# A change to a kernel

A Trainium2 kernel in Tile. Each change is traced through the code before it is run; then its result is given, and at the end why.

## The inputs

From the reference program:

~~~python
D_MODEL = 2048
BATCH = 1
SEQ = 256
DEPTH = 1
EPS = 1e-6
ROPE_THETA = 500000.0
HEAD_DIM = 128
ROPE_DIM = HEAD_DIM // 4
GDN_HEADS = 8
GDN_DK = HEAD_DIM
GDN_DV = HEAD_DIM
GDN_CONV = 4
GDN_CHUNK = 64
NSA_HEADS = 16
NSA_GROUPS = 2
NSA_HPG = NSA_HEADS // NSA_GROUPS
NSA_DK = HEAD_DIM
CMP_LEN = 32
CMP_STRIDE = 16
CMP_HIDDEN = 256
SLC_LEN = 64
SLC_TOPK = 16
WIN = 512
NSA_QBLOCK = 64
PEER_HEADS = 8
PEER_NKEYS = 128
PEER_EXPERTS = PEER_NKEYS * PEER_NKEYS
PEER_QDIM = 256
PEER_TOPK = 16
PEER_TOKBLOCK = 128
GDN_QK_W = GDN_HEADS * GDN_DK
GDN_V_W = GDN_HEADS * GDN_DV
NSA_Q_W = NSA_HEADS * NSA_DK
NSA_KV_W = NSA_GROUPS * NSA_DK
IN_WIDTHS = (GDN_QK_W, GDN_QK_W, GDN_V_W, GDN_V_W, GDN_HEADS, GDN_HEADS,
             NSA_Q_W, NSA_KV_W, NSA_KV_W, NSA_KV_W, NSA_KV_W, NSA_KV_W, NSA_KV_W, 3 * NSA_HEADS,
             D_MODEL, D_MODEL)
D_IN = 2 * GDN_QK_W + 2 * GDN_V_W + 2 * GDN_HEADS + NSA_Q_W + 6 * NSA_KV_W + 3 * NSA_HEADS + 2 * D_MODEL
NEG = -1e30
~~~

The reference program's inputs, by name, type and shape:

~~~text
x: float32 [1, 256, 2048]
c: float32 [1, 2048]
positions: int32 [1, 256]
ada_w: float32 [1, 2048, 12288]
ada_b: float32 [1, 12288]
norm1_w: float32 [1, 2048]
norm2_w: float32 [1, 2048]
w_in: float32 [1, 2048, 11840]
gdn_conv_w: float32 [1, 4, 3072]
gdn_A_log: float32 [1, 8]
gdn_dt_bias: float32 [1, 8]
gdn_norm_w: float32 [1, 128]
cmp_pos_k: float32 [1, 32, 128]
cmp_w1_k: float32 [1, 4096, 256]
cmp_w2_k: float32 [1, 256, 128]
cmp_pos_v: float32 [1, 32, 128]
cmp_w1_v: float32 [1, 4096, 256]
cmp_w2_v: float32 [1, 256, 128]
w_branch_gdn: float32 [1, 1024, 2048]
w_branch_nsa: float32 [1, 2048, 2048]
w_out: float32 [1, 2048, 2048]
peer_wq: float32 [1, 2048, 2048]
peer_keys1: float32 [1, 8, 128, 128]
peer_keys2: float32 [1, 8, 128, 128]
peer_u: float32 [1, 16384, 2048]
peer_v: float32 [1, 16384, 2048]
final_norm_w: float32 [2048]
~~~

## The kernel

This version passes the check below. Parts that the changes do not touch are left out, as marked.

~~~python
from contextlib import ExitStack
import numpy as np
import concourse.bass as bass
from concourse import mybir
F32 = mybir.dt.float32
F32R = mybir.dt.float32r
BF = mybir.dt.bfloat16
I32 = mybir.dt.int32
U32 = mybir.dt.uint32
AF = mybir.ActivationFunctionType
OP = mybir.AluOpType
AX = mybir.AxisListType
# ... lines 13 to 20 left out
NHN = 16
# ... lines 22 to 54 left out
    same = ch[:, None] == ch[None, :]
    parts = []
    def add(name, a):
        a = np.asarray(a, np.float32).reshape(128, -1)
        _CONSTS[name] = (sum(p.shape[1] for p in parts), a.shape[1])
        parts.append(a)
# ... lines 61 to 77 left out
    for tb in range(2):
# ... lines 79 to 120 left out
    w = i["peer_wq"][0]
    d["wq"] = np.concatenate([_ktiled(w[:, :512], 512), w[:, 512:].reshape(2, 8, 128, 12, 128)
                              .transpose(3, 0, 2, 1, 4).reshape(-1)])
    d["keys"] = f(np.stack([i["peer_keys1"][0], i["peer_keys2"][0]]).transpose(3, 0, 1, 2).reshape(128, 2048))
    d["u"] = f(i["peer_u"][0].reshape(128, 128, 2, 8, 128).transpose(1, 2, 4, 3, 0).reshape(-1))
    d["v"] = f(i["peer_v"][0].reshape(128, 128, 2, 1024).transpose(2, 1, 0, 3).reshape(-1))
    d["fnw"] = f(i["final_norm_w"].reshape(D))
    return d
def flat(ap, off, *dims):
    return bass.AP(tensor=ap.tensor, offset=ap.offset + off, ap=[list(x) for x in dims])
FLY = 4
NMIX = 2
AHEAD = 2
NMORE = 6
PACE = 4.5
PACE2 = 3.3
G2PACE = 4.4
RPACE = 2.0
NSPL = 5
# ... lines 140 to 147 stand in the diff
WO = [(512 * j, 512) for j in range(4)]
SLICES = [(0, 1), (1, 1)] + [(2 * i, 2) for i in range(1, 8)]
PART = "ma0 mb0 ma1 mb1 ma2".split()
ORDER = "vcvs h1 h2 h3 h4 h5 h6 h7 ma0 mb0 kskw vw ma1 mb2 mb1 ma2".split()
CMP_AT = "h2 h3 h4 h5 h6 h7 kskw vw".split()
COVER_N = [["ma3"], ["mb3", "wg0"], ["wg1", "wg2"], ["wg3"]]
class Stop(Exception):
    pass
class Times:
    TABLES = {AF.Silu: 1, AF.Sigmoid: 2, AF.Exp: 3, AF.Sqrt: 4, AF.Ln: 5, AF.Sin: 6, AF.Gelu_apprx_tanh: 7}
    def __init__(self):
        self.free = dict.fromkeys([*"PVSGQD", "DQ"], 0.0)
        self.by, self.ready, self.used = {}, {}, {}
        self.slots, self.array = {}, []
        self.mark, self.table = 0.0, 0
    def tile(self, key, bufs, t):
        old = self.slots.setdefault(key, [])
        n = t.tensor.name
        self.ready[n] = self.used[n] = self.used.get(old[-bufs], 0.0) if len(old) >= bufs else 0.0
        old.append(n)
    def cost(self, e, op, out, ins, kw):
        n = out.free_size()
        if op == "dma_start":
            return 1.0 if e == "G" else 0.06
        if e == "P":
# ... lines 173 to 183 left out
        if e == "G":
# ... lines 185 to 187 left out
    def beside(self, lhsT, out):
        r, c = lhsT.start_partition(), out.start_partition()
        new = r, r + lhsT.partition_size(), c, c + out.partition_size()
        if self.array and all(new[1] <= o[0] or o[1] <= new[0] or new[3] <= o[2] or o[3] <= new[2] for o in self.array):
            self.array.append(new)
            return True
        self.array = [new]
# ... lines 195 to 197 left out
    def note(self, e, op, args, kw):
# ... lines 199 to 202 left out
        start = self.free[e]
        for a in ins:
            n = a.tensor.name
            by = self.by.get(n)
            start = max(start, self.ready.get(n, 0.0)
                        + (0.0 if by == e else 0.26 if e == "P" else 0.2 if by == "P" else 0.13))
# ... lines 209 to 215 left out
        end = start + c
        self.free[e] = end
        if op == "dma_start":
            size = outs[0].nbytes() if callable(outs[0].nbytes) else outs[0].nbytes
            d = "DQ" if e == "Q" else "D"
            self.free[d] = max(self.free[d], end) + size / 360e3
            end = self.free[d] + 2.0
        for a in aps + outs:
            n = a.tensor.name
            self.used[n] = max(self.used.get(n, 0.0), end)
        for a in outs:
            self.ready[a.tensor.name], self.by[a.tensor.name] = end, e
        self.mark = max(self.mark, end)
class Timed:
    def __init__(self, engine, e, times):
        self.engine, self.e, self.times = engine, e, times
    def __getattr__(self, op):
        f = getattr(self.engine, op)
        def g(*args, **kw):
            r = f(*args, **kw)
            self.times.note(self.e, op, args, kw)
            return r
        return g
class TimedPool:
    def __init__(self, pool, name, bufs, times):
        self.pool, self.name, self.bufs, self.times = pool, name, bufs, times
    def tile(self, shape, dtype, name, tag=None, bufs=None):
        kw = {}
        if tag is not None:
            kw["tag"] = tag
        if bufs is not None:
            kw["bufs"] = bufs
        t = self.pool.tile(shape, dtype, name=name, **kw)
        self.times.tile((self.name, tag or name), bufs or self.bufs, t)
        return t
class Background:
    def __init__(self, times, cap, fill, pace):
        self.times, self.cap, self.queue, self.active = times, cap, [], []
        self.fill, self.pace, self.next_fill = fill, pace, 0.0
    def now(self):
        return self.times.free["P"]
    def add(self, gen):
        self.queue.append(gen)
    def step(self):
        while len(self.active) < self.cap and self.queue:
            self.active.append([self.queue.pop(0), 0.0])
        for task in list(self.active):
            if task[1] > self.now():
                continue
            self.times.mark = 0.0
            try:
                v = next(task[0])
                task[1] = -v if v and v < 0 else max(self.times.mark + LAG, v or 0.0)
# ... lines 269 to 273 left out
    def until(self, test):
        n = 0
        while not test():
# ... lines 277 to 279 left out
            if not test():
                t = min((task[1] for task in self.active), default=0.0)
                self.times.free["P"] = max(t, self.now() + 0.1)
# ... lines 283 to 291 left out
    def give(self, k=1):
        self.n += k
class Lanes:
    def __init__(self, n):
        self.free = list(range(n))
    def take(self):
        while not self.free:
            yield
        return self.free.pop(0)
    def give(self, i):
        self.free.append(i)
# ... lines 303 to 316 left out
def _build(nc, tc, A, out, stacks, dump, at, stop_at):
    times = Times()
    V, S, G, PE, SP = (Timed(e, n, times) for e, n in (
        (nc.vector, "V"), (nc.scalar, "S"), (nc.gpsimd, "G"), (nc.tensor, "P"), (nc.sync, "Q")))
    def stack():
        stacks.append(ExitStack())
        return stacks[-1]
    def pool(st, name, bufs=1, space=None, side=None):
        kw = {}
        if space is not None:
            kw["space"] = space
        if side is not None:
            kw["side"] = side
        return TimedPool(st.enter_context(tc.tile_pool(name=name, bufs=bufs, reuse_waits="tile", **kw)), name, bufs, times)
    LEFT, RIGHT = "left", "right"
    top = stack()
    cst = pool(top, "cst", side=LEFT)
    pss = pool(top, "pss", 8, PSUM)
    dram = pool(top, "dram", 1, DRAM)
    def ps():
        return pss.tile([128, 512], F32, name="ps")
    def act(out, in_, func, bias=0.0, scale=1.0, **kw):
        return S.activation(out, in_, func, bias=bias, scale=scale, **kw)
    def acc2():
        t0=times.free["P"]
        bg.until(lambda: banks.n > 1)
        if times.free["P"]>t0+0.05: print('acc2',round(t0,1),'->',round(times.free["P"],1))
        banks.n -= 2
        return [ps(), ps()]
    bg = Background(times, 8, lambda: "first" in done and next(ada_gen, None), lambda: PACE2 if "o7" in done else PACE)
    done = set()
    banks = Tokens(6)
    def wait_for(what):
        while what not in done:
            yield
    def need(*what):
        t0=times.free["P"]
        bg.until(lambda: all(w in done for w in what))
        if times.free["P"]>t0+0.05: print('need',what[:3],round(t0,1),'->',round(times.free["P"],1))
    class Stream:
        def __init__(self, jobs, nraw, nsplit, more=None, nmore=0, until=0):
            self.st = stack()
            self.raws = pool(self.st, "raws", nraw, side=LEFT)
            self.his = pool(self.st, "his", nsplit, side=LEFT)
            self.los = pool(self.st, "los", nsplit, side=LEFT)
            self.jobs, self.nraw, self.nsplit = jobs, nraw, nsplit
            self.pieces = [(i, hf) for i, j in enumerate(jobs) for hf in range(j[3] or 1)]
            self.raw, self.where, self.ready = [], [], []
            self.got = 0
            self.room, self.open_raw = [(self.raws, nraw), (more, nmore)], [0, 0]
            self.until = until
            self.open_cut = 0
            self.held = False
            self.hold = False
        def load(self):
            while len(self.raw) < len(self.jobs):
                early = len(self.raw) < self.until
                which = [i for i in ((1, 0) if early else (0,)) if self.open_raw[i] < self.room[i][1]]
                if not which:
                    break
                src, off, n, _, *stride = self.jobs[len(self.raw)]
# ... lines 378 to 382 left out
        def advance(self, busy):
            self.load()
            while len(self.ready) < len(self.pieces):
                i, hf = self.pieces[len(self.ready)]
# ... lines 387 to 395 left out
                r = self.raw[i][:, hf * n:(hf + 1) * n]
# ... lines 397 to 402 left out
                if hf == cuts - 1:
# ... lines 404 to 416 left out
        def close(self):
            assert self.got == len(self.pieces)
            self.st.close()
# ... lines 420 to 507 left out
    G.dma_start(ccom, A["consts"][:, :c_com])
# ... lines 509 to 512 left out
    def dense(accs, lhi, llo, w, ks, first, last, name=None, ready=None):
        for k in ks:
            if ready:
                need(ready(k))
            h, l = stream.get()
            hs, ls = h[:, :w], l[:, :w]
            for tb in range(2):
                a = accs[tb][:, :w]
                PE.matmul(a, lhi(k, tb), hs, start=k == first, stop=False)
                PE.matmul(a, lhi(k, tb), ls, start=False, stop=False)
                PE.matmul(a, llo(k, tb), hs, start=False, stop=k == last)
# ... lines 524 to 526 left out
    def dense_all(n, lhi, llo, nk, w=512, ready=None):
        a = acc2()
# ... lines 529 to 537 left out
        sb = sbp.tile([128, 512], F32, name="adas", bufs=2)
# ... lines 539 to 555 left out
    def ada_late(parts, crow, acol, row, room):
# ... lines 557 to 566 left out
        for i, part in enumerate(parts):
# ... lines 568 to 580 left out
            if part in (G1, G2):
# ... lines 582 to 585 left out
                G.dma_start(flat(modr, D if part == G2 else 0, (128, 16), (1, 128)), row)
            done.add(part)
# ... lines 588 to 590 left out
                       lambda m: sbp.tile([128, 512], F32, name="adas", bufs=2))
    def ada_until(*parts):
        def test():
            return all(part in done for part in parts)
        while not test():
            next(ada_gen, None)
            bg.step()
            times.free["P"] += 0.5
# ... lines 599 to 603 left out
    for tb in range(2):
# ... lines 605 to 607 left out
    G.dma_start(adabT, A["ada_bT"])
    G.dma_start(n1T, A["n1T"])
    G.dma_start(n2T, A["n2T"])
# ... lines 611 to 629 left out
    c0, h0 = acc2(), acc2()
# ... lines 631 to 659 left out
    for tb in range(2):
        x_norm(tb)
    for tb in range(2):
# ... lines 663 to 670 left out
    for step in order:
        if step == "ada":
            next(u_gen, None)
            continue
        sl, n, ks = step
        if n == "c0" and sl < len(SLICES) - 1:
            u_gen = ada_front(sl + 1)
        if n in PART:
            a = acc2()
            dense(a, lhs(hhi), lhs(hlo), 512, ks, ks[0], ks[-1])
            for tb in range(2):
                if sl == 0:
                    (S.copy if tb else V.tensor_copy)(pt[n][:, tb, :], a[tb])
                else:
                    V.tensor_tensor(pt[n][:, tb, :], pt[n][:, tb, :], a[tb], OP.add)
            banks.give(2)
            if sl == len(SLICES) - 2:
                G.dma_start(partd[PART.index(n)], pt[n])
        else:
            dense(c0 if n == "c0" else h0, lhs(hhi), lhs(hlo), WIN_AT[n][1], ks, 0, 15)
    st_x.close()
    st_m.close()
    done.add("first"); print("first", round(times.free["P"],1))
    G.dma_start(crowd, crow[0:1, :])
    def oT(t):
        return lambda k, tb: t[:, k, tb * 128:(tb + 1) * 128]
    def proj(n):
        return dense_all(n, lhs(hhi), lhs(hlo), KT, WIN_AT[n][1])
    st_o = stack()
    oaT = pool(st_o, "oaT", side=RIGHT)
    oah = oaT.tile([128, NHG, T], F32R, name="oah")
    oal = oaT.tile([128, NHG, T], F32R, name="oal")
    rp = pool(st_f, "rp", side=LEFT)
    st_g = stack()
    pg = pool(st_g, "pg", side=RIGHT)
    sig = per.tile([128, 2, 64], F32, name="sig")
    gates = per.tile([128, 2, NHN, 3], F32, name="gates")
    gnw = per.tile([128, 1], F32, name="gnw")
    convw = per.tile([128, 3, 8, 4], F32, name="convw")
    rc = per.tile([128, 2, 32], F32, name="rc")
    rs = per.tile([128, 2, 32], F32, name="rs")
    gg = per.tile([128, 2, 8], F32, name="gg")
    Gc = per.tile([128, 2, 8], F32, name="Gc")
    nGc = per.tile([128, 2, 8], F32, name="nGc")
    gam = per.tile([128, 2, 8], F32, name="gam")
    bgm = per.tile([128, 2, 8], F32, name="bgm")
    ekd = per.tile([128, 2, 8], F32, name="ekd")
    ekn = per.tile([128, 2, 2, 8], F32, name="ekn")
    ge = per.tile([128, 4, 8], F32, name="ge")
    kcT = per.tile([128, 2, 2, T], F32, name="kcT")
    beta = sig[:, :, 8:16]
    E = pg.tile([128, 8, 2, 64], F32, name="E")
    halves = (slice(0, 64), slice(64, 128))
    def pre_task():
        ab = E[:, 0]
        for tb in range(2):
            V.tensor_copy(ab[:, tb, :], c0[tb][:, :64])
        banks.give()
        posi = per.tile([128, 2], I32, name="posi")
        posf = per.tile([128, 2], F32, name="posf")
        dtb = per.tile([128, 8], F32, name="dtb")
        alog = per.tile([128, 8], F32, name="alog")
        G.dma_start(posi, A["pos"])
        G.dma_start(dtb, flat(A["dtb"], 0, (0, 128), (1, 8)))
# ... lines 735 to 740 stand in the diff
            V.tensor_scalar(gates[:, tb, :, 0], gates[:, tb, :, 0], C("cmpv")[:, tb:tb + 1], None, op0=OP.mult)
        yield
        V.tensor_copy(posf, posi)
        ang, rn = (E[:, 1, i].rearrange("p (b s n) -> p b s n", b=2, s=2) for i in range(2))
        TWO_PI = 6.283185307179586
        P1, P2, P3 = 6.28125, 0.0019340515136718750, 1.2556659146e-06
        for tb in range(2):
            for s in range(2):
                V.tensor_scalar(ang[:, tb, s, :], C("inv"), posf[:, tb:tb + 1], None, op0=OP.mult)
        V.tensor_scalar(rn, ang, 1.0 / TWO_PI, None, op0=OP.mult)
        V.tensor_scalar(rn[:, :, 0, :], rn[:, :, 0, :], 0.25, None, op0=OP.add)
        V.tensor_scalar(rn, rn, 12582912.0, None, op0=OP.add)
        V.tensor_scalar(rn, rn, 12582912.0, None, op0=OP.subtract)
        yield
        for cpart in (P1, P2, P3):
            V.scalar_tensor_tensor(ang, rn, -cpart, ang, op0=OP.mult, op1=OP.add)
        V.tensor_scalar(ang[:, :, 0, :], ang[:, :, 0, :], TWO_PI / 4, None, op0=OP.add)
        PI32 = 3.1415925
        V.tensor_scalar(ang, ang, PI32, -PI32, op0=OP.min, op1=OP.max)
# ... lines 760 to 764 left out
        done.add("rope")
# ... lines 766 to 787 left out
        for tb in range(2):
            PE.matmul(p[:, 8 * tb:8 * tb + 8], C("tri"), gg[:, tb, :], start=True, stop=True)
            PE.matmul(p[:, 16 + 8 * tb:24 + 8 * tb], C("same"), gg[:, tb, :], start=True, stop=True)
            for hf in range(2):
                o = 32 + 8 * (2 * tb + hf)
                PE.matmul(p[:, o:o + 8], C(f"ind{hf}"), gg[:, tb, :], start=True, stop=True)
# ... lines 794 to 797 left out
        for hf in range(2):
            V.tensor_scalar(ekn[:, :, hf], ekd, C(f"ind{hf}")[:, 0:1], None, op0=OP.mult)
# ... lines 800 to 802 left out
        for h0 in (0, 4):
            yield from banks.take()
# ... lines 805 to 817 left out
        done.add("pre")
# ... lines 819 to 830 left out
    def kv_rot(a, o, dst, free):
        rts = []
        for tb in range(2):
            r = rp.tile([128, 2, 128], F32, name="kv_t", bufs=3)
            S.copy(r, a[tb][:, o:o + 256].rearrange("p (g d) -> p g d", g=2))
            rts.append(r)
        banks.give(free)
        yield from wait_for("rope")
        yield
        for tb in range(2):
            rope(rts[tb], rts[tb], tb, 2)
        yield
        yield from banks.take()
        p = ps()
        for tb in range(2):
            transpose_to(p[:, tb * 256:(tb + 1) * 256], rts[tb], 2)
        yield
        V.tensor_copy(dst.rearrange("p g (b t) -> p b g t", b=2), p.rearrange("p (b g t) -> p b g t", b=2, g=2))
        banks.give()
    tk_in, tk_nz, tk_cv, tk_o1, tk_end = Tokens(2), Tokens(FLY + 1), Tokens(2), Tokens(NO1), Tokens(1)
    solving = {}
    gsq = pg.tile([128, 128], F32, name="gsq")
# ... lines 853 to 860 stand in the diff
    def gdn_head(h, a):
        yield from tk_in.take()
        yield from tk_nz.take()
        qkv = pg.tile([128, 2, 384], F32, name="qkv", bufs=2)
        nz = pg.tile([128, 2, 128], F32, name="nz", bufs=FLY + 1)
        for tb in range(2):
            (V.tensor_copy if tb else S.copy)(qkv[:, tb, :], a[tb][:, :384])
            act(nz[:, tb, :], a[tb][:, 384:512], AF.Silu)
        banks.give(2)
        yield from wait_for("pre")
        if h >= FLY:
            yield from wait_for(f"o{h - FLY}")
        yield from tk_cv.take()
        yield
        cv = pg.tile([128, 3, T], F32, name="cv", bufs=FLY)
        for i in range(3):
            p = ps()
            for tb in range(2):
                PE.transpose(p[:, tb * 128:(tb + 1) * 128], qkv[:, tb, i * 128:(i + 1) * 128], ident)
# ... lines 880 to 889 left out
        yield from banks.take()
        pA = ps()
        pqk = pA.rearrange("p (b w d) -> p b w d", b=2, w=2)
        for tb in range(2):
            for w in range(2):
                PE.transpose(pqk[:, tb, w], cv[:, w, tb * 128:(tb + 1) * 128], ident)
        yield
        sc = pg.tile([128, 6, 2], F32, name="gsc", bufs=FLY)
        for w in range(2):
            for tb in range(2):
                act(gsq, pqk[:, tb, w], AF.Square, accum_out=sc[:, w, tb:tb + 1])
        act(sc[:, 0:2, :], sc[:, 0:2, :], AF.Sqrt, bias=epst)
        yield
        V.reciprocal(sc[:, 0:2, :], sc[:, 0:2, :])
        V.tensor_scalar(sc[:, 0, :], sc[:, 0, :], SCALE, None, op0=OP.mult)
        V.tensor_tensor(sc[:, 2, :], sc[:, 1, :], sc[:, 1, :], OP.mult)
        V.tensor_tensor(sc[:, 3, :], beta[:, :, h], sc[:, 1, :], OP.mult)
        V.tensor_tensor(sc[:, 4, :], beta[:, :, h], sc[:, 2, :], OP.mult)
        V.tensor_tensor(sc[:, 5, :], bgm[:, :, h], sc[:, 2, :], OP.mult)
        yield
        p = ps()
        pv = p[:, 0:256].rearrange("p (b d) -> p b d", b=2)
        for tb in range(2):
# ... lines 913 to 922 stand in the diff
        tk_cv.give()
        yield
        lane = h % LANES
        if h >= LANES:
            yield from wait_for(f"solved{h // LANES - 1}")
        QKm = pg.tile([128, 2, 2, 64], F32, name="QKm", bufs=FLY)
        solving[h] = solve(h, lane, cv, sc, kb, vb, QKm)
        left = [solving[i] for i in range(h - lane, h - lane + LANES) if i in solving]
        if len(left) == LANES:
            while left:
                left = [s for s in left if next(s, s) is not s]
                if left:
                    yield
            done.add(f"solved{h // LANES}")
        else:
            yield from wait_for(f"solved{h // LANES}")
        yield
        WT, U = kb, vb
        st = None
        yield from tk_o1.take()
        yield from banks.take()
        o1 = pg.tile([128, 2, 128], F32, name="o1", bufs=NO1)
        G.memset(o1[0:64, 0, :], 0.0)
        po = ps()
        pov = po[:, 0:256].rearrange("p (b d) -> p b d", b=2)
        for n in range(4):
            tb, hf = n // 2, n % 2
            r = slice(64 * hf, 64 * hf + 64)
            if n:
                p = ps()
                PE.matmul(p[:, 0:128], WT[:, tb, :], st, start=True, stop=True)
                PE.matmul(p[:, 128:256], cv[:, 0, 128 * tb:128 * tb + 128], st, start=True, stop=True)
                V.tensor_tensor(U[r, tb, :], U[r, tb, :], p[r, 0:128], OP.subtract)
                act(o1[r, tb, :], p[r, 128:256], AF.Copy, scale=gam[r, tb, h:h + 1])
                yield
            if n < 3:
                p = ps()
                PE.matmul(p[:, 0:128], kd[:, n, :], U[:, tb, :], start=True, stop=True)
                new = pg.tile([128, 128], F32, name="st", bufs=4)
                if n:
                    V.scalar_tensor_tensor(new, st, ge[:, n, h:h + 1], p[:, 0:128], op0=OP.mult, op1=OP.add)
                else:
                    V.tensor_copy(new, p[:, 0:128])
                st = new
            if hf:
                PE.matmul(pov[:, tb], QKm[:, tb].rearrange("p c i -> p (c i)"), U[:, tb, :], start=True, stop=True)
            yield
        yield from tk_end.take()
        so = pg.tile([128, 4], F32, name="so", bufs=3)
        V.tensor_tensor(o1, o1, pov, OP.add)
        banks.give()
        yield
        o2 = pg.tile([128, 2, 128], F32, name="o2", bufs=1)
        for tb in range(2):
            act(o2[:, tb, :], o1[:, tb, :], AF.Square, scale=sc[:, 0, tb:tb + 1], accum_out=so[:, tb:tb + 1])
        act(so[:, 2:4], so[:, 0:2], AF.Sqrt, bias=epst, scale=1.0 / 128)
        yield
        V.reciprocal(so[:, 2:4], so[:, 2:4])
        V.tensor_tensor(so[:, 2:4], so[:, 2:4], sc[:, 0, :], OP.mult)
        for tb in range(2):
            V.scalar_tensor_tensor(o2[:, tb, :], o1[:, tb, :], so[:, 2 + tb:3 + tb], nz[:, tb, :],
                                   op0=OP.mult, op1=OP.mult)
        tk_nz.give()
        tk_o1.give()
        yield
        p = ps()
        pv = transpose_to(p, o2, 2).rearrange("p b t -> p (b t)")
        act(oah[:, h, :], pv, AF.Copy, scale=gnw)
        V.scalar_tensor_tensor(oal[:, h, :], pv, gnw, oah[:, h, :], op0=OP.mult, op1=OP.subtract)
        tk_end.give()
        done.add(f"o{h}"); print(f"o{h}", round(times.free["P"],1))
    def solve(h, lane, cv, sc, kb, vb, QKm):
        p2 = ps()
        pqk = p2[:, 0:256].rearrange("p (b a t) -> p b a t", b=2, a=2)
        for tb in range(2):
            for r in halves:
                ts_ = slice(tb * 128 + r.start, tb * 128 + r.stop)
                PE.matmul(pqk[r, tb], cv[:, 1, ts_], cv[:, 0:2, ts_], start=True, stop=True)
        L = pg.tile([128, 2, 64], F32, name=f"L{lane}")
        for tb in range(2):
            V.scalar_tensor_tensor(L[:, tb, :], pqk[:, tb, 1], sc[:, 4, tb:tb + 1], E[:, h, tb, :],
                                   op0=OP.mult, op1=OP.mult)
        for tb in range(2):
            V.tensor_tensor(Em, E[:, h, tb, None, :].to_broadcast([128, 2, 64]), inclTd, OP.mult)
# ... lines 1007 to 1013 stand in the diff
        yield
        XY = pg.tile([128, 2, 2, 64], F32, name=f"XY{lane}")
        V.tensor_tensor(XY[:, :, 0], C("identc")[:, None, :].to_broadcast([128, 2, 64]), Cl, OP.subtract)
        Cl = level(1)
        yield
        p = ps()
        pt_ = p[:, 0:128].rearrange("p (b t) -> p b t", b=2)
        for tb in range(2):
            chunkwise(pt_[:, tb], XY[:, tb, 0], C("identc"))
        S.copy(XY[:, :, 1], pt_)
        yield
        for l in range(1, 6):
            p = ps()
            pn1 = p[:, 0:128].rearrange("p (b t) -> p b t", b=2)
            for tb in range(2):
                chunkwise(pn1[:, tb], Cl[:, tb], XY[:, tb, 1])
            N1 = pg.tile([128, 2, 64], F32, name=f"N1{lane}")
            S.copy(N1, pn1)
            if l < 5:
                Cl = level(l + 1)
# ... lines 1034 to 1042 left out
            else:
                Y = Yd[lane]
# ... lines 1045 to 1049 left out
        for tb in range(2):
# ... lines 1051 to 1056 left out
    def kc_task():
        yield from kv_rot(c0, 64, kcT[:, 0], 1)
        done.add("kc")
# ... lines 1060 to 1063 left out
    def vcvs_task(a):
        vt = []
        for tb in range(2):
# ... lines 1067 to 1073 left out
        for tb in range(2):
            transpose_to(p[:, tb * 256:(tb + 1) * 256], vt[tb], 2)
        S.copy(kcT[:, 1].rearrange("p g (b t) -> p b g t", b=2), p.rearrange("p (b g t) -> p b g t", b=2, g=2))
        yield from wait_for("kc")
# ... lines 1078 to 1081 left out
        done.add("vc")
    def kskw_task(a):
        for w in range(2):
            yield from kv_rot(a, 256 * w, kT[:, :, w, :], 2 * w)
        done.add("k")
    def vw_task(a):
        for tb in range(2):
            V.tensor_copy(vsw[:, tb, 1], a[tb][:, 0:256].rearrange("p (g d) -> p g d", g=2))
        banks.give(2)
        done.add("vw")
# ... lines 1092 to 1094 left out
    def cover(n):
# ... lines 1096 to 1098 left out
        at = mixd[2 * int(n[2]) + (n[1] == "b")]
        if n[0] == "w":
            G.dma_start(t, at)
            a = dense_all(n, oT(oah), oT(oal), 8)
        elif n in PART:
            G.dma_start(t, partd[PART.index(n)])
            a = acc2()
# ... lines 1106 to 1110 left out
        for tb in range(2):
# ... lines 1112 to 1124 left out
    G.memset(vcm, 0.0)
# ... lines 1126 to 1129 left out
    G.dma_start(cpos, A["cposT"].rearrange("p (a l) -> p a l", a=2))
    G.dma_start(cw2, A["cw2"].rearrange("p (a b d) -> p a b d", a=2, b=2))
    blocks = [pb.tile([128, 4, 2, 16], F32, name=f"blocks{i}") for i in range(3)]
    for b in blocks:
        G.memset(b[:, :, :, 15], 0.0)
# ... lines 1135 to 1141 left out
    def cmp_task():
        need("vc")
# ... lines 1144 to 1159 left out
        bg.add(cmp_end(hs))
        yield
    def cmp_end(hs):
        yield times.ready[hs.tensor.name] + LAG
        p = ps()
        for hb in range(2):
            for w in range(2):
                o, a = 64 * hb + 32 * w, 256 * w + 128 * hb
                PE.matmul(p[:, o:o + 32], hs[:, a:a + 128], C("selc"), start=True, stop=True)
        ht = pb.tile([128, 2, 2, 2, 16], F32, name="ht_c")
        act(ht, p[:, 0:128].rearrange("p (b w g n) -> p b w g n", b=2, w=2, g=2), AF.Gelu_apprx_tanh)
        yield
        p = ps()
        for hb in range(2):
            PE.matmul(p[:, 0:32], cw2[:, 0, hb, :], ht[:, hb, 0].rearrange("p g n -> p (g n)"),
                      start=hb == 0, stop=hb == 1)
        for g in range(2):
            for hb in range(2):
                PE.matmul(p[0:16, 128 + 128 * g:256 + 128 * g], ht[:, hb, 1, g], cw2[:, 1, hb, :],
                          start=hb == 0, stop=hb == 1)
        V.tensor_copy(kcm, p[:, 0:32].rearrange("p (g n) -> p g n", g=2))
        V.tensor_copy(vcm[0:16], p[0:16, 128:384].rearrange("p (g d) -> p g d", g=2))
        done.add("cmp"); print("cmp", round(times.free["P"],1))
    cmp_gen = cmp_task()
    kv_tasks = dict(vcvs=vcvs_task, kskw=kskw_task, vw=vw_task)
    for n in ORDER:
        if n[0] == "m":
            cover(n)
            continue
        a = proj(n)
        bg.add(kv_tasks[n](a) if n in kv_tasks else gdn_head(int(n[1:]), a))
    nq = proj("nq0")
    need("cmp", "k", "vw", *[f"o{h}" for h in range(NHG)])
    st_b.close()
    st_g.close()
    dump("oah", oah)
    dump("oal", oal)
    dump("kT", kT)
    dump("vsw", vsw)
    obT = pool(st_o, "obT", side=RIGHT)
    obh = obT.tile([128, NHN, T], F32R, name="obh")
    obl = obT.tile([128, NHN, T], F32R, name="obl")
    st_n = stack()
    pn = pool(st_n, "pn", side=RIGHT)
    identb = per.tile([128, 128], BF, name="identb")
# ... lines 1205 to 1208 left out
    for tb in range(2):
        V.tensor_copy(cmpmb[:, tb, :], C(f"cmpm{tb}"))
    def q_task(j, a):
        qs = []
        for tb in range(2):
# ... lines 1214 to 1219 left out
        for tb in range(2):
# ... lines 1221 to 1223 left out
        for tb in range(2):
# ... lines 1225 to 1228 left out
        yield from wait_for("cmp")
# ... lines 1230 to 1233 left out
    for t in PTcs:
        G.memset(t, 0.0)
    def head_task(h, q):
        g = h // 8
        yield from tk_h.take()
        yield from banks.take(2)
# ... lines 1240 to 1247 left out
        for tb in range(2):
# ... lines 1249 to 1264 left out
        for tb in range(2):
# ... lines 1266 to 1271 left out
        V.tensor_tensor(sm, sm, gates[:, :, h, :], OP.mult)
        for w in range(2):
            V.tensor_scalar(P0[:, w, :], P0[:, w, :], sm[:, 0, 1 + w:2 + w], None, op0=OP.mult)
        for tb in range(2):
# ... lines 1276 to 1279 left out
        lane = yield from pts.take()
        PTc = PTcs[lane]
        yield from tk_t.take()
# ... lines 1283 to 1286 left out
            PE.transpose(pA[:, w * 256:w * 256 + 128], P0[:, w, :], ident)
            PE.transpose(pA[:, w * 256 + 128:w * 256 + 256], P1[:, w, 0:128], ident)
        S.copy(PT0, pA.rearrange("p (w t) -> p w t", w=2))
        for w in range(2):
            PE.transpose(pB[:, w * 128:(w + 1) * 128], P1[:, w, 128:256], ident)
        for tb in range(2):
            PE.transpose(pB[0:15, 256 + tb * 128:384 + tb * 128], Pc[:, tb, 0:15], ident)
        V.tensor_copy(PT1, pB[:, 0:256].rearrange("p (w t) -> p w t", w=2))
        V.tensor_copy(PTc[0:15, :], pB[0:15, 256:512])
        tk_h.give()
        yield
        tk_t.give()
        p = ps()
        po = p[:, 0:T]
        PE.matmul(po, vcm[:, g, :], PTc, start=True, stop=False)
        for w in range(2):
            PE.matmul(po, vsw[:, 0, w, g], PT0[:, w, :], start=False, stop=False)
        for w in range(2):
            PE.matmul(po[:, 128:256], vsw[:, 1, w, g], PT1[:, w, :], start=False, stop=w == 1)
        S.copy(obh[:, h, :], po)
        V.tensor_tensor(obl[:, h, :], po, obh[:, h, :], OP.subtract)
        pts.give(lane)
        done.add(f"b{h}"); print(f"b{h}", round(times.free["P"],1))
    for j in range(4):
        bg.add(q_task(j, proj(f"nq{j}") if j else nq))
        for n in COVER_N[j]:
            cover(n)
    pn0 = dense_all("wn0", oT(obh), oT(obl), 16, ready=lambda k: f"b{k}")
    bg.drain()
    dump("obh", obh)
    dump("obl", obl)
    st_n.close()
    st_f.close()
    st_y = stack()
    yTp = pool(st_y, "yT", side=LEFT)
    yh = yTp.tile([128, KT, T], F32R, name="yh")
    yl = yTp.tile([128, KT, T], F32R, name="yl")
    st_w = stack()
    yw = pool(st_w, "yw", side=RIGHT)
    def to_lhs(p, hi, lo):
        S.copy(hi, p)
        V.tensor_tensor(lo, p, hi, OP.subtract)
    def y_task(j, y):
        yield times.ready[y.tensor.name] + LAG
        for tb in range(2):
# ... lines 1332 to 1335 left out
        done.add(f"y{j}")
    def mix_load(j):
        sa = yw.tile([128, 2, 512], F32, name="sa", bufs=2)
        sb = yw.tile([128, 2, 512], F32, name="sb", bufs=2)
        G.dma_start(sa, mixd[2 * j])
        G.dma_start(sb, mixd[2 * j + 1])
# ... lines 1342 to 1348 left out
        for tb in range(2):
# ... lines 1350 to 1365 left out
    G.dma_start(g1b, flat(modr, 0, (0, 128), (1, D)))
# ... lines 1367 to 1369 left out
    def x1_part(tb, j, c, a, xr):
# ... lines 1371 to 1374 left out
        G.dma_start(x1d[tb, :, c], x1[:, tb, c])
# ... lines 1376 to 1381 left out
    def xr_load(j):
        o, w = WO[j]
        xr = xp.tile([128, 2, 512], F32, name="xr", bufs=2)
        G.dma_start(xr[:, :, :w], A["x"][:, :, o:o + w].rearrange("b p d -> p b d"))
        return xr
    xrs = [xr_load(0)]
    for j, (o, w) in enumerate(WO):
# ... lines 1389 to 1396 left out
        else:
            act(r1, ss1[:, :, 0], AF.Sqrt)
            po = acc2()
            dense(po, oT(yh), oT(yl), w, range(16 - NLAST), 0, 15)
            last = [stream.get() for _ in range(NLAST)]
            for tb in range(2):
                for i, (h, l) in enumerate(last):
# ... lines 1404 to 1426 left out
    def h2_pairs(k2s):
        new = [ps() for _ in k2s]
        for tb in range(2):
            for k2, p in zip(k2s, new):
# ... lines 1431 to 1434 left out
        return new
# ... lines 1436 to 1479 left out
    G.dma_start(keys.rearrange("p w h k -> p (w h k)"), A["keys"])
# ... lines 1481 to 1492 left out
    gate = tmp(256)
# ... lines 1494 to 1505 left out
    def route_task():
        for h in range(8):
            yield from wait_for(f"qh{h}")
# ... lines 1509 to 1536 left out
        for tb in range(2):
# ... lines 1538 to 1544 left out
                    V.tensor_tensor(eq, eq, iif[:, tb, w, hs_, None, :].to_broadcast([128, 4, 16, 16]), OP.mult)
                    yield bg.now() + RPACE
                    V.tensor_reduce(eidx[:, w, tb, :].rearrange("p (h s) -> p h s", h=8)[:, hs_], eq, axis=AX.X,
                                    op=OP.add)
                    yield bg.now() + RPACE
        for tb in range(2):
            V.tensor_tensor(gw[:, tb], scv[:, tb], scv[:, tb, :, 0:1].to_broadcast([128, 8, 16]), OP.subtract)
        yield bg.now() + RPACE
        act(gw, gw, AF.Exp)
        yield bg.now() + RPACE
        sm = vv[:, 0, 0, :, 0:2].rearrange("p h b -> p b h")
        V.tensor_reduce(sm, gw, axis=AX.X, op=OP.add)
        V.reciprocal(sm, sm)
        V.tensor_tensor(gw, gw, sm[:, :, :, None].to_broadcast([128, 2, 8, 16]), OP.mult)
        yield bg.now() + RPACE
        for dst, src in zip((*ij, gate), (eidx[:, 0], eidx[:, 1], gw.rearrange("p b h s -> p b (h s)"))):
            S.copy(dst, transpose_to(ps(), src, 2).rearrange("p b t -> p (b t)"))
            yield bg.now() + RPACE
        for n in range(3):
            V.tensor_copy(gs[n], gate)
            if n < 2:
                V.tensor_tensor(gate, gate, gs[n], OP.subtract)
        done.add("gate"); print("gate", round(times.free["P"],1))
    def stat256(p, h, l, k0, n):
        for k in range(n):
            kk = k0 + k
            w, wl_ = h[:, k * 128:(k + 1) * 128], l[:, k * 128:(k + 1) * 128]
            a, b = h2h[kk // 4][:, kk % 4, :], h2l[kk // 4][:, kk % 4, :]
            PE.matmul(p, w, a, start=kk == 0, stop=False)
            PE.matmul(p, w, b, start=False, stop=False)
            PE.matmul(p, wl_, a, start=False, stop=kk == 15)
            bg.step()
    bg.add(route_task())
    for ct in range(16):
        if ct < 4:
            S.copy(qhs[ct], q4[ct][:, :T])
        else:
            p = ps()
            for i in range(4):
                h, l = stream.get()
                stat256(p[:, :T], h, l, 4 * i, 4)
            S.copy(qhs[ct], p[:, :T])
        if ct % 2:
            done.add(f"qh{ct // 2}")
    j_there, t_there = 0, 0
    def gate_task():
        nonlocal t_there
        nt = 4
        yield from wait_for("gate")
# ... lines 1594 to 1600 left out
        def make(t0):
            oi = ep.tile([128, 128, nt], BF, name="oi", bufs=2)
            ow = ep.tile([128, 3, 128, nt], BF, name="ow", bufs=2)
            over = lambda a: a[:, None, t0:t0 + nt].to_broadcast([128, 128, nt])
# ... lines 1605 to 1609 left out
            ones[t0] = oi, ow
        def products(t0):
            oi, ow = ones.pop(t0)
# ... lines 1613 to 1616 left out
            sums[t0] = p
        def put(t0):
            nonlocal t_there
            pv = sums.pop(t0).rearrange("p (t j) -> p j t", t=nt)
            for q, (a, b) in enumerate(((0, JA), (JA, 128))):
                m = min(max(j_there, a), b)
                x = act_by[q][:, :, t0:t0 + nt]
                if m > a:
                    V.tensor_tensor(x[:, :m - a], x[:, :m - a], pv[:, a:m], OP.mult)
                if m < b:
                    S.copy(x[:, m - a:], pv[:, m:b])
            t_there = t0 + nt
        yield from make(0)
        yield pause()
        for t0 in range(0, T, nt):
            if t0 + nt < T:
                yield from make(t0 + nt)
                yield -pause()
            if t0:
                put(t0 - nt)
            yield pause()
            products(t0)
            yield pause()
        put(T - nt)
        done.add("gates"); print("gates", round(times.free["P"],1))
    bg.add(gate_task())
    for j in range(128):
        if j == JA:
            need("gate")
        p = ps()
        for i in range(4):
            h, l = stream.get()
            stat256(p[:, :T], h, l, 4 * i, 4)
        a = at_j(j)
        n = t_there
        if n:
            t = ep.tile([128, T], F32, name="aj", bufs=2)
            act(t[:, :n], p[:, :n], AF.Gelu_apprx_tanh)
            V.tensor_tensor(a[:, :n], a[:, :n], t[:, :n], OP.mult)
        if n < T:
            act(a[:, n:], p[:, n:T], AF.Gelu_apprx_tanh)
        j_there = j + 1
    need("gates")
    st_e.close()
    wp = pool(stack(), "wp", side=RIGHT)
    at("u")
    vp_ = lambda: hp.tile([128, 1024], F32, name="ht")
    ssf = sp.tile([128, 2, 4], F32, name="ssf")
    rf = sp.tile([128, 2], F32, name="rf")
    g2b, fwb, x1l = [], [], [None, None]
    def last_load(dst, src):
        G.dma_start(dst, src)
        return dst
    def x1_load(half):
        x1l[half] = [last_load(vp_(), x1d[tb, :, 1024 * half:1024 * half + 1024]) for tb in range(2)]
    def g2_task():
        crow = [last_load(vp_(), flat(crowd, 1024 * i, (0, 128), (1, 1024))) for i in range(2)]
        room, small = vp_(), vp_()
        x1_load(0)
        start = bg.now()
        for m, v in enumerate(ada_late((G2,), lambda q: crow[q // 2][:, q % 2 * 512:q % 2 * 512 + 512],
                                       small[:, 0:64].rearrange("p (n q) -> p n q", q=4), small[0:16, 128:256],
                                       lambda m: room[:, m % 2 * 512:m % 2 * 512 + 512])):
            yield max(start + G2PACE * m, v or 0.0)
        for half in range(2):
            g2b.append(last_load(vp_(), flat(modr, D + 1024 * half, (0, 128), (1, 1024))))
        x1_load(1)
        for half in range(2):
            fwb.append(last_load(vp_(), flat(A["fnw"], 1024 * half, (0, 128), (1, 1024))))
        done.add("last"); print("last", round(times.free["P"],1))
    bg.add(g2_task())
    def w_split(j):
        a = at_j(j)
        wh = wp.tile([128, T], F32R, name="wh", bufs=AHEAD + 1)
        wl_ = wp.tile([128, T], F32R, name="wl", bufs=AHEAD + 1)
        S.copy(wh, a)
        V.tensor_tensor(wl_, a, wh, OP.subtract)
        return wh, wl_
    def x2_square(half, tb, c, acc):
        act(acc, x1l[half][tb][:, 512 * c:512 * c + 512], AF.Square, accum_out=ssf[:, tb, 2 * half + c:2 * half + c + 1])
    def x2(half, tb, c, acc, between=lambda: None):
        cs_ = slice(512 * c, 512 * c + 512)
        x = x1l[half][tb][:, cs_]
        V.tensor_tensor(acc, acc, g2b[half][:, cs_], OP.mult)
        between()
        V.tensor_tensor(x, x, acc, OP.add)
    def x2_task(accs):
        yield bg.now() + 4.0
        act(rf, ssf[:, :, 0], AF.Sqrt)
        yield bg.now() + 4.0
        for tb in range(2):
            for c in range(2):
# ... lines 1709 to 1712 left out
        for tb in range(2):
# ... lines 1714 to 1730 left out
    def products(acc, w, tb, piece, first, last):
        c = slice(tb * 128, (tb + 1) * 128)
        PE.matmul(acc, w[0][:, c], piece[0], start=first, stop=False)
        PE.matmul(acc, w[0][:, c], piece[1], start=False, stop=False)
        PE.matmul(acc, w[1][:, c], piece[0], start=False, stop=last)
# ... lines 1736 to 1738 left out
    for half in range(2):
# ... lines 1740 to 1748 left out
        need("last")
        if half == 0:
            bg.add(x2_task(accs))
    bg.drain()
    pieces = [stream.get() for _ in range(4)]
    for tb in range(2):
        for n in range(2):
            for i in range(2):
                products(accs[tb][n], ws[i], tb, pieces[2 * i + n], False, i == 1)
            if (tb, n) == (1, 1):
                x2(1, tb, n, accs[tb][n], lambda: last0(0))
                x2_square(1, tb, n, accs[tb][n])
                last1(0)
            else:
                x2(1, tb, n, accs[tb][n])
                x2_square(1, tb, n, accs[tb][n])
            if (tb, n) == (1, 0):
                norm(0)
    norm(1)
    last0(1)
    last1(1)
    stream.close()
    print("end",times.free)
def kernel(**inputs):
    import concourse.bacc as bacc
    import concourse.tile as tile
    from concourse.bass_utils import run_bass_kernel_spmd
    arrays = layout({n: np.asarray(a) for n, a in inputs.items()})
    nc = bacc.Bacc("TRN2", target_bir_lowering=False, num_devices=1)
    A = {n: nc.dram_tensor(n, a.shape, mybir.dt.from_np(a.dtype), kind="ExternalInput").ap() for n, a in arrays.items()}
    out = nc.dram_tensor("out", (2, 128, D), F32, kind="ExternalOutput").ap()
    with tile.TileContext(nc) as tc:
        build(nc, tc, A, out)
    r = run_bass_kernel_spmd(nc, [arrays], core_ids=[0])
    return r.results[0]["out"].reshape(1, T, D)
~~~

## The check

Each version is built for the chip and then run in the instruction-level simulator with its race detector on. The run must end, and the outputs must be finite and agree with the reference within bounds. A version can fail by a data race, a semaphore race, a deadlock, NaN or inf, wrong values, a read of memory that it has not written, or a refusal by the build. The simulator fills memory that was never written with NaN and refuses most reads of bytes that still belong to an earlier tile. Tile gives a tile its slot at its first write; tiles of one tag take their slots in the order in which the code first writes them, while other ready work may be reordered; a deadlock over slots is found when the kernel is built. The race detector takes semaphore waits and drains, with what follows from them, as order. Queue order serves between TensorE's matmuls and transposes, except in the row-tile case below; on another engine it does not order a compute instruction's write after an earlier compute instruction's read, whatever the distance. It also counts as data races, when nothing orders them, two engines on one PSUM bank and 32-partition quadrant, reads included; two matmuls from different row tiles of one tiling mode into one bank and quadrant; and two Pool instructions in which different Q7 cores both read or both write the same 16 partitions, the cores being counted from each operand's start partition. A wait on an engine's compute instruction covers its earlier compute instructions. Most reads of SBUF or PSUM bytes last written under another tensor's name are refused, padding included.

## Change 1, to the kernel above

~~~diff
--- before.py
+++ after.py
@@ -140,8 +140,8 @@
 NRAW = 4
 LAG = 0.5
 NLAST = 4
-LANES = 2
-NO1 = 2
+LANES = 4
+NO1 = 4
 TKT = 2
 GEND = 20.0
 NPAIR = 3
@@ -735,6 +735,8 @@
         G.dma_start(alog, flat(A["alog"], 0, (0, 128), (1, 8)))
         G.dma_start(gnw, flat(A["gnw"], 0, (1, 128), (1, 1)))
         G.dma_start(convw, A["convw"].rearrange("p (a b c) -> p a b c", a=3, b=8))
+        for y in Yd:
+            G.memset(y, 0.0)
         act(sig, ab, AF.Sigmoid)
         V.tensor_copy(gates, sig[:, :, 16:64].rearrange("p b (h c) -> p b h c", c=3))
         for tb in range(2):
@@ -853,8 +855,6 @@
     Em = pg.tile([128, 2, 64], F32, name="Em")
     inclTd = C("inclTd").rearrange("p (c j) -> p c j", c=2)
     Yd = [pg.tile([128, 2, 128], F32, name=f"Yd{i}") for i in range(LANES)]
-    for y in Yd:
-        G.memset(y, 0.0)
     def chunkwise(out, lhsT, rhs):
         for r in halves:
             PE.matmul(out[r], lhsT[r], rhs[r], start=True, stop=True)
@@ -913,10 +913,10 @@
             PE.transpose(pv[:, tb], cv[:, 2, tb * 128:(tb + 1) * 128], ident)
         kb = pg.tile([128, 2, 128], F32, name="kb", bufs=FLY)
         vb = pg.tile([128, 2, 128], F32, name="vb", bufs=FLY)
-        kd = pg.tile([128, 4, 128], F32, name="kd", bufs=FLY)
+        kd = pg.tile([128, 3, 128], F32, name="kd", bufs=FLY)
         for tb in range(2):
             act(kb[:, tb, :], pqk[:, tb, 1], AF.Copy, scale=sc[:, 5, tb:tb + 1])
-            for hf in range(2):
+            for hf in range(2 - tb):
                 act(kd[:, 2 * tb + hf, :], pqk[:, tb, 1], AF.Copy, scale=ekn[:, tb, hf, h:h + 1])
             act(vb[:, tb, :], pv[:, tb], AF.Copy, scale=sc[:, 3, tb:tb + 1])
         banks.give()
@@ -1007,7 +1007,7 @@
             V.tensor_tensor(QKm[:, tb], pqk[:, tb, 0, None, :].to_broadcast([128, 2, 64]), Em, OP.mult)
         yield
         def level(l):
-            Cl = pg.tile([128, 2, 64], F32, name=f"Cl{lane}", bufs=2)
+            Cl = pg.tile([128, 2, 64], F32, name=f"Cl{lane}")
             V.tensor_tensor(Cl, L, C(f"lev{l}")[:, None, :].to_broadcast([128, 2, 64]), OP.mult)
             return Cl
         Cl = level(0)
~~~

### Trace

1. Hunks in order.
 - `LANES` 2→4, `NO1` 2→4: the solver groups, the per-lane tags L, XY, N1, Cl, Yd, the count of `tk_o1`, and the bufs of `o1`.
 - `pre_task` gains the Yd memsets on Pool.
 - The set-up memsets of Yd go.
 - `kd` goes from 4 to 3 planes, and the inner loop becomes `range(2 - tb)`.
 - `Cl{lane}` goes from 2 slots to the default of 1.

2. Yd: are the zeros written before use, and does the name exist?
 - `pre_task` is a generator and looks up `Yd` at its first `next`. Between its definition and the `Yd = [...]` line only definitions and left-out lines are printed, and adding a task does not run it.
 - `solve` reads `Yd[lane]` only after `yield from wait_for("pre")` in `gdn_head`. `done.add("pre")` comes after the memsets in the same generator, so the memset is traced first.
 - The tile tracks the dependence between Pool and the later engines. The memset covers all of `[128, 2, 128]`, so the off-diagonal blocks are zero. The operand is SBUF, legal on Pool.
 - No explicit wait went with the removed block.

3. kd: tb=0 gives hf 0, 1, so planes 0 and 1. tb=1 gives hf 0, so plane 2. The reader is `PE.matmul(p[:, 0:128], kd[:, n, :], ...)` under `if n < 3`, so n = 0, 1, 2. Each plane read is written, and none is out of bounds.

4. Cl with one slot: does a new level overwrite one still wanted?
 - First trip: `Cl = level(0)`, yield, XY reads Cl, then `Cl = level(1)`. The last read is traced before the next write.
 - Middle trip, l=3: `chunkwise(pn1[:, tb], Cl[:, tb], XY[:, tb, 1])` runs for both tb, then `Cl = level(4)`. The old tile has no remaining name after the rebind.
 - Last trip, l=5: no new level. The new write depends on matmuls that need only XY and the old Cl, so there is no cycle.
 - Lines 1034 to 1042 are left out, but they can name only the new Cl.

5. Space. Per lane before: L 512, XY 1024, N1 512, Cl 1024, Yd 1024 = 4096 bytes, times 2 = 8192. After: 3584 times 4 = 14336. `o1` adds 2 × 1024 and kd saves 4 × 512. Net growth is 6144 bytes per partition. The pool total cannot be formed from the printed lines, so a refusal for space stays open.

6. Grouping: can four heads meet in a group?
 - h=0..3 have `h >= FLY` false, and cv, sc, kb, vb, kd and QKm have 4 slots each. `tk_cv` has 2 tokens but is given back before the solve.
 - h=4..7 wait for o0..o3, which need only `solved0`. They then wait for `solved1`, which needs all of 4..7.
 - `tk_nz` has 5 tokens, enough for a group of four. The Python-level waiting has no cycle here.

7. The recurrence after a solve. All four heads of a group are freed by one `done.add(f"solved{h // LANES}")`. `yield from tk_o1.take()` formerly let two through and now lets four. What else in that section is counted?
 - po: one bank token each, from `Tokens(6)`. A running projection holds 2, leaving at most 4.
 - o1: 4 slots, matching.
 - st: `new = pg.tile([128, 128], F32, name="st", bufs=4)`, not changed.

8. Run st by hand with heads A, B, C, D side by side.
 - n=0: each head traces `V.tensor_copy(new, p[:, 0:128])`. Tiles A0, B0, C0, D0 take the four slots.
 - n=1, first part: matmuls read st; yield. Nothing is freed, since st has another reader.
 - n=1, second part, in the head that gets there first, say A: `V.scalar_tensor_tensor(new, st, ge[:, n, h:h + 1], p[:, 0:128], ...)`. It writes A1 and reads A0.
 - A1 needs a slot at this first write. A0 is released only after this same instruction. B0, C0 and D0 are released after the instructions that first write B1, C1 and D1, which come later in the order of the tag. No slot can come free.
 - With two heads the peak was A0, B0, A1, B1, at most 4, so a slot was always there. With three: A0, B0, C0, A1 fit, and A0 then frees for B1. Four heads with all first states before any second one is a closing condition.

9. Does the skew between heads break that condition?
 - The head that drives the solve adds `solved` and yields at once; the other three leave `wait_for` at their next step and yield once. So the driver may be one step ahead.
 - Driver ahead: D0; then A0, B0, C0 while D does its n=1 matmuls; then D1. Still four first states before D1.
 - If the driver were behind by about one step: A0, B0, C0; D0 while they do the n=1 matmuls; then A1. Same result. The two steps between a first state and a second give this room.

10. Do bank tokens break it?
 - `yield from banks.take()` needs four free. In group 0, head 5 can hold 2 banks while it waits for `tk_nz`, and with the next `acc2` at most 2 would remain, which staggers the heads. That depends on timing that the page does not fix.
 - In group 1, heads 4..7 have all given their accumulators back. The foreground (`ma0`, `mb0`, `kskw`, `vw`) holds 2, and `kv_rot` takes a bank only for short times. Four tokens may be there. Two groups give two chances, and the second has less against it.

11. Neighbours. The memset of o1 covers `[0:64, 0]`; n=1, 2, 3 write the other three quarters before `V.tensor_tensor(o1, o1, pov, OP.add)`. so and o2 are guarded by `tk_end` with one token. Transient `ps()` tiles in the four solves each have their readers traced before the next yield where the lines are printed, so six tokens plus the spare banks hold.

12. Weighing. The moved memset, kd and Cl hold. The fault is the st tag: four slots for four concurrent recurrences, where each step needs its old state and a new one together. The cycle is over slots, so the build would be expected to report it. The residual doubts are a space refusal from 6 KiB of growth, and bank tokens staggering both groups. The forecast is a deadlock.

Verdict before the run: it deadlocks (chance of passing: 17 in 100).

### Result

The version deadlocked.

~~~text
DeadlockException: Deadlock detected!
Tile st_6788 (needed by I-6789, InstTensorScalarPtr from kernel.py::235) is waiting for a slot of tag 'st' (without tag= or offset=, a tile's tag is its name) of pool 'pg' (bufs=4); all of that tag's slots are held by st_6740, st_6747, st_6754, st_6761.
Tile adas_6835 (needed by I-6836, InstDMACopy from kernel.py::235) is waiting for a slot of tag 'adas' (without tag= or offset=, a tile's tag is its name) of pool 'adasb' (bufs=2); all of that tag's slots are held by adas_6733, adas_6774.
Tile ps_6801 (needed by I-6802, InstMatmult from kernel.py::235) is waiting for a slot of tag 'ps' (without tag= or offset=, a tile's tag is its name) of pool 'pss' (bufs=8); all of that tag's slots are held by ps_6110, ps_6111, ps_6737, ps_6744, ps_6751, ps_6786, ps_6791, ps_6796.
If the tiles on a line above must be live at the same time, raise bufs= for their tag or give some of them another tag.
  line 1780, in kernel: with tile.TileContext(nc) as tc:
~~~

## Trying a fix

Step 8 of the trace found it. `st_6788`, first written by I-6789, the `InstTensorScalarPtr`, is the second state that needs a slot. `st_6740`, `st_6747`, `st_6754` and `st_6761` are the four first states. `NO1` at 4 requires a fifth slot; the `adas_6835` and `ps_6801` lines likely follow.

~~~diff
--- before.py
+++ after.py
@@ -959,5 +959,5 @@
                 p = ps()
                 PE.matmul(p[:, 0:128], kd[:, n, :], U[:, tb, :], start=True, stop=True)
-                new = pg.tile([128, 128], F32, name="st", bufs=4)
+                new = pg.tile([128, 128], F32, name="st", bufs=NO1 + 1)
                 if n:
                     V.scalar_tensor_tensor(new, st, ge[:, n, h:h + 1], p[:, 0:128], op0=OP.mult, op1=OP.add)
~~~

`tk_o1` admits four recurrences, each with one live state, so `NO1 + 1` leaves one slot for the new state; writing it lets the old one go for the next head. Four `po` tiles, two accumulators and transient `ps` tiles should then drain within eight slots. The extra slot costs 512 bytes per partition, making the growth 6656. The unprinted pool total and the one-slot `Cl` beside left-out lines remain the main risks. Chance of passing: 80 in 100.

The patched version passed the check.

The run confirms that one slot beyond `NO1` lets the build finish, and that the larger pool total and the one-slot `Cl` pass; it was not run on a chip. The patch cures the fault and keeps every line of change 1 as it stood. That the `adas` and `ps` waits merely followed is borne out.

## Why change 1 failed

The deciding rule comes from the stated check: a tile gets its slot at its first write, and tiles of one tag are first written in code order. An instruction that writes a new tile while it reads the old one of the same tag therefore needs both slots at once. Before the change `NO1 = 2` protected these lines, because two heads need at most 2 × 2 = 4 slots.

On a chip. The build stops while the instructions are being ordered, so no program exists and nothing reaches a chip.

The trace in hindsight. Step 8 decided it, by running `st` with four heads. The message bears out step 8. It shows no skewed order, so the cases of step 9 remain reasoned. Step 2 is false in words where it says that "only definitions and left-out lines" are printed between `pre_task` and `Yd`. The token line that begins `tk_in, tk_nz`, `solving = {}` and `gsq = pg.tile(...)` stand there too; none runs the generator, so its finding survives.

The counts of step 5 hold: 8192 to 14336 bytes, net growth 6144. The patched version adds 512 bytes and passes, which settles its space doubt. Step 10 left bank timing open; the failing run shows that staggering did not save the build, but not in which group it stopped.

To carry over. When a change lets more generators run one section at once, recount every tag allocated there, including untouched ones. Where an instruction writes a new tile while reading the old one of the same tag, N slots of that tag are too few once N users each hold one and each must write a new tile before its old one is released.
